# A change to a kernel

A Trainium2 kernel in Tile. Each change is traced through the code before it is run; then its result is given, and at the end why.

## The inputs

From the reference program:

~~~python
D_MODEL = 2048
BATCH = 1
SEQ = 256
DEPTH = 2
N_EVEN = (DEPTH + 1) // 2
N_ODD = DEPTH // 2
A_HEADS = 8
A_DK = 128
A_DV = 128
A_QK = A_HEADS * A_DK
A_WIDTH = A_HEADS * A_DV
B_HEADS = 8
B_DK = 128
B_DV = 128
B_QK = B_HEADS * B_DK
B_WIDTH = B_HEADS * B_DV
CONV_K = 4
CHUNK = 64
EVEN_IN = 2 * A_QK + 2 * A_WIDTH + 2 * B_QK + 2 * B_WIDTH + 2 * B_HEADS
EVEN_OUT = A_WIDTH + B_WIDTH
C_HEADS = 16
C_GROUPS = 4
C_HPG = C_HEADS // C_GROUPS
C_DK = 128
C_DV = 128
C_Q = C_HEADS * C_DK
C_KV = C_GROUPS * C_DK
CMP_LEN = 32
CMP_STRIDE = 16
SEL_BLOCK = 64
N_SEL = 8
WINDOW = 512
Q_BLOCK = 128
SEL_Q_BLOCK = 64
SEL_FORCE = 1e4
ODD_IN = C_Q + 6 * C_KV + 3 * C_HEADS
ODD_OUT = C_HEADS * C_DV
D_FF = -(-8 * D_MODEL // (3 * 256)) * 256
NORM_EPS = 1e-6
NEG_INF = -1e30
kernel_name = 'hybrid_hgrn2_gdn_nsa_sandwich'
_drawn_inputs = setup_inputs
def setup_inputs(seed: int = 0) -> dict:
    key = jax.random.key(seed)
    ks = jax.random.split(key, 20)
    f32 = jnp.float32
    nrm = lambda k, shape: jax.random.normal(k, shape, f32)
    w = lambda k, shape, fan_in: nrm(k, shape) * fan_in ** -0.5
    dt = jnp.exp(jax.random.uniform(ks[6], (N_EVEN, B_HEADS), f32, np.log(1e-3), np.log(1e-1)))
    return {
        'x': nrm(ks[0], (BATCH, SEQ, D_MODEL)),
        'norm_g': 1.0 + 0.05 * nrm(ks[1], (DEPTH, 4, D_MODEL)),
        'ab_w_in': w(ks[2], (N_EVEN, D_MODEL, EVEN_IN), D_MODEL),
        'hgrn_lb_logits': 0.5 * nrm(ks[3], (N_EVEN, A_QK)),
        'gdn_conv_w': w(ks[4], (N_EVEN, CONV_K, 2 * B_QK + B_WIDTH), CONV_K),
        'gdn_a_log': jnp.log(jax.random.uniform(ks[5], (N_EVEN, B_HEADS), f32, 1.0, 16.0)),
        'gdn_dt_bias': dt + jnp.log(-jnp.expm1(-dt)),
        'hgrn_norm_g': 1.0 + 0.05 * nrm(ks[7], (N_EVEN, A_DV)),
        'gdn_norm_g': 1.0 + 0.05 * nrm(ks[8], (N_EVEN, B_DV)),
        'ab_w_out': w(ks[9], (N_EVEN, EVEN_OUT, D_MODEL), EVEN_OUT),
        'nsa_w_in': w(ks[10], (N_ODD, D_MODEL, ODD_IN), D_MODEL),
        'nsa_cmp_pos': 0.1 * nrm(ks[11], (N_ODD, 2, CMP_LEN, C_DK)),
        'nsa_cmp_w1': w(ks[12], (N_ODD, 2, CMP_LEN * C_DK, C_DK), CMP_LEN * C_DK),
        'nsa_cmp_w2': w(ks[13], (N_ODD, 2, C_DK, C_DK), C_DK),
        'nsa_w_out': w(ks[14], (N_ODD, ODD_OUT, D_MODEL), ODD_OUT),
        'ffn_w_gu': w(ks[15], (DEPTH, D_MODEL, 2 * D_FF), D_MODEL),
        'ffn_w_down': w(ks[16], (DEPTH, D_FF, D_MODEL), D_FF),
    }
def setup_inputs(seed=0):
    import zlib
    import numpy as np
    out = dict(_drawn_inputs(seed))
    spreads = {}
    factors = {}
    for name, (base, spread) in spreads.items():
        noise = np.random.default_rng([zlib.crc32(name.encode()), seed]).standard_normal(out[name].shape)
        drawn = base * np.exp(spread * noise) if base else spread * noise
        out[name] = __import__('jax').numpy.asarray(drawn.astype(out[name].dtype))
    for name, factor in factors.items():
        out[name] = (out[name] * factor).astype(out[name].dtype)
    return out
~~~

## The kernel

This version passes the check below. Parts that the changes do not touch are left out, as marked.

~~~python
import math
from contextlib import ExitStack
import numpy as np
import concourse.bass as bass
import concourse.tile as tile
from concourse import mybir
F32 = mybir.dt.float32
F32R = mybir.dt.float32r
I32 = mybir.dt.int32
U8 = mybir.dt.uint8
AF = mybir.ActivationFunctionType
OP = mybir.AluOpType
PSUM = bass.MemoryType.PSUM
DRAM = bass.MemoryType.DRAM
TABLES = {AF.Exp: "natural_log_exp_and_others", AF.Ln: "natural_log_exp_and_others",
          AF.Silu: "silu_and_others", AF.Sigmoid: "sigmoid_and_others"}
P = 128
T = 256
NT = T // P
D = 2048
DT = D // P
H = 8
D_FF = 5632
FT = D_FF // P
F_CUTS = (0, 15, 30, 44)
EPS = 1e-6
KC = 8
GRP = 4
NRAW = 4
NSPLIT = 9
LOOK = 6
AHEAD, MA, RA = 2, 2, 2
WARM = (1, 4, 10, 6)
SLACK = 0.0
SLACK_Q = -0.4
CH = KC * P
BIG = 1e30
NC_HEADS = 16
G = 4
HPG = 4
CMP_LEN = 32
CMP_STRIDE = 16
NCMP = (T - CMP_LEN) // CMP_STRIDE + 1
QSCALE = P ** -0.5
K0 = [0, 1, 2, 3, 8, 9, 10, 11, 12, 13, 4, 5, 14, 15, 6, 7]
LEVELS = (1, 2, 4, 8, 16, 32, 64)
C_ID, C_ONES, C_UC, C_UP, C_SF = range(5)
N_CONST = 5
B = 32
SMALL = [m for m in LEVELS if m < B]
class Clock:
    def __init__(self):
        self.at = dict(tensor=0.0, scalar=0.0, vector=0.0, gpsimd=0.0, sync=0.0)
        self.seen = {}
        self.chain = None
    @staticmethod
    def latency(a, b):
        if a == b == "tensor":
            return 0.0
        if a == "sync":
            return 2.0
        return 0.13 + 0.13 * (a == "tensor") + 0.15 * (b == "tensor")
    @staticmethod
    def span(ap):
        row = ap.ap[0][0]
        lo = ap.offset % row
        return lo, lo + 1 + sum((n - 1) * s for s, n in ap.ap[1:])
    def spend(self, engine, us, reads, writes):
        start = self.at[engine]
        spans = [(self.seen.setdefault(x.name, []), self.span(x), w) for xs, w in ((reads, False), (writes, True)) for x in xs]
        for seen, (lo, hi), write in spans:
            for lo1, hi1, end, by, wrote in seen:
                if lo < hi1 and lo1 < hi and (write or wrote):
                    start = max(start, end + self.latency(by, engine))
        end = self.at[engine] = start + us
        for seen, (lo, hi), write in spans:
            seen[:] = [e for e in seen if not (lo <= e[0] and e[1] <= hi and (write or (e[3] == engine and not e[4])))]
            seen.append((lo, hi, end, engine, write))
        if self.chain is not None:
            self.chain.ready = max(self.chain.ready, end + self.latency(engine, "tensor"))
    def wait(self, t):
        self.at["tensor"] = max(self.at["tensor"], t)
class Chain:
    def __init__(self, clock, steps):
        self.clock, self.steps, self.ready = clock, steps, clock.at["tensor"]
    def step(self):
        outer, self.clock.chain = self.clock.chain, self
        more = next(self.steps, "end") != "end"
        self.clock.chain = outer
        return more
class Timed:
    COST = dict(scalar=(0.1, 0.0009), vector=(0.06, 0.00105), gpsimd=(0.1, 0.0025))
    def __init__(self, engine, name, clock):
        self.engine, self.name, self.clock = engine, name, clock
    def enter(self, op, a, kw):
        if op == "dma_start":
            x, load = (kw["out"], True) if kw["out"].space != DRAM else (kw["in_"], False)
            self.clock.spend("sync", 0.1 + math.prod(x.shape[1:]) / 700, () if load else (x,), (x,) if load else ())
            return
        if op == "preload_act_table_set":
            self.clock.spend(self.name, 1.3, (), ())
            return
        aps = list(enumerate(a)) + list(kw.items())
        writes = [x for k, x in aps if k in (0, "out", "accum_out") and hasattr(x, "ap")]
        reads = [x for k, x in aps if k not in (0, "out", "accum_out") and hasattr(x, "ap")]
        n = math.prod(writes[0].shape[1:])
        if self.name == "tensor":
            passes = 2 if op == "transpose" else 1 if kw["rhs"].dtype == F32R else 4
            us = max(n * passes, 2 * writes[0].shape[0] * min(passes, 2)) / 2400
        else:
            fixed, each = self.COST[self.name]
            us = fixed + n * each * (1.6 if self.name == "gpsimd" and len(reads) < 2 else 1)
        self.clock.spend(self.name, us, reads, writes)
    def __getattr__(self, op):
        f = getattr(self.engine, op)
        def timed(*a, **kw):
            self.enter(op, a, kw)
            return f(*a, **kw)
        return timed
class TimedCore:
    def __init__(self, nc, clock):
        self.nc, self.clock = nc, clock
        for name in clock.at:
            setattr(self, name, Timed(getattr(nc, name), name, clock))
    def __getattr__(self, name):
        return getattr(self.nc, name)
class Weights:
    def __init__(self, nc, raw_pool, hi_pool, lo_pool):
        self.nc, self.raw_pool, self.hi_pool, self.lo_pool = nc, raw_pool, hi_pool, lo_pool
        self.loads = []
        self.items = []
        self.raw, self.there, self.parts = {}, {}, {}
        self.loaded = self.split = self.used = self.live = self.held = 0
    def add(self, src):
        kn, c = src.shape[1], src.shape[2]
        step = max(1, min(kn, CH // 2 // c, KC // 2))
        for k in range(0, kn, step):
            self.items.append((len(self.loads), k, min(step, kn - k), k + step >= kn))
        self.loads.append(src)
    def _load(self):
        src = self.loads[self.loaded]
        n = src.shape[1] * src.shape[2]
        raw = self.raw_pool.tile([P, CH], F32, name="raw", tag="raw")
        self.nc.sync.dma_start(out=raw[:, :n], in_=src.rearrange("p k c -> p (k c)"))
        self.raw[self.loaded], self.there[self.loaded] = raw, self.nc.clock.at["sync"] + 2.0
        self.loaded += 1
        self.live += 1
    def top_up(self, limit=NRAW):
        while self.loaded < len(self.loads) and self.live < limit:
            self._load()
    def _split(self):
        nc, i = self.nc, self.split
        ld, k, kn, last = self.items[i]
        while self.loaded <= ld:
            self._load()
        c = self.loads[ld].shape[2]
        w = self.raw[ld][:, k * c:(k + kn) * c]
        hi = self.hi_pool.tile([P, CH // 2], F32R, name="hi", tag="hi")[:, :kn * c]
        lo = self.lo_pool.tile([P, CH // 2], F32R, name="lo", tag="lo")[:, :kn * c]
        nc.scalar.copy(hi, w)
        nc.vector.tensor_sub(lo, w, hi.bitcast(F32))
        self.parts[i] = (hi, lo)
        self.held += 1
        if last:
            del self.raw[ld]
            self.live -= 1
        self.split += 1
        self.top_up()
    def prepare(self, n):
        while self.split < min(self.used + n, len(self.items)) and self.held < NSPLIT:
            ld = self.items[self.split][0]
            if self.there.get(ld, 1e9) > self.nc.clock.at["scalar"] + 0.5:
                break
            self._split()
    def take(self):
        i = self.used
        while self.split <= i:
            assert self.held < NSPLIT
            self._split()
        self.used += 1
        ld, k, kn, last = self.items[i]
        c = self.loads[ld].shape[2]
        hi, lo = self.parts.pop(i)
        return [(hi[:, j * c:(j + 1) * c], lo[:, j * c:(j + 1) * c]) for j in range(kn)]
    def free(self):
        self.held -= 1
def trunk(tc, I, out, depth=2, parts=("mix", "ffn")):
    clock = Clock()
    nc = TimedCore(tc.nc, clock)
    with ExitStack() as ctx:
        def pool(name, bufs, **kw):
            return ctx.enter_context(tc.tile_pool(name=name, bufs=bufs, **kw))
        cst = pool("cst", 1)
        big = pool("big", 1)
        W = Weights(nc, pool("wraw", NRAW), pool("whi", NSPLIT), pool("wlo", NSPLIT))
        ev = pool("ev", 2)
        psg = pool("psg", 4, space=PSUM)
        psx = pool("psx", 4, space=PSUM)
        ctx.enter_context(tc.manual_schedule())
        plan = []
        soon, queue = [], []
        S = {}
        def start(gens, steps):
            gens.append(Chain(clock, steps))
        def advance(gens, n, always=False):
            slack = SLACK if gens is soon else SLACK_Q
            for g in gens[:n]:
                if always:
                    clock.wait(g.ready - slack)
                if g.ready <= clock.at["tensor"] + slack and not g.step():
                    gens.remove(g)
        def tick():
            advance(soon, len(soon))
            advance(queue, 3)
        def flush(*lists):
            for gens in lists:
                while gens:
                    advance(gens, len(gens) if gens is soon else 3, always=True)
        def pause(n):
            for _ in range(n):
                yield
        def later(n, steps):
            yield from pause(n)
            yield from steps
        live = [0]
        spare, freed = set(), []
        held = {"g": 0, "u": 0}
        def grab(tag):
            while held[tag] >= 2:
                yield
            held[tag] += 1
        def drop(tag):
            held[tag] -= 1
        def ps_tile():
            while live[0] >= 4:
                assert soon
                advance(soon, len(soon), always=True)
            live[0] += 1
            if len(freed) > 3:
                clock.wait(freed.pop(0))
            return psg.tile([P, 2 * T], F32, name="ps", tag="ps")
        def ps_free(ps):
            if id(ps) in spare:
                spare.remove(id(ps))
            else:
                live[0] -= 1
                freed.append(clock.chain.ready if clock.chain else clock.at["vector"])
        px_uses = []
        def px(shape):
            x = psx.tile(shape, F32, name="px", tag="px")
            px_uses.append(clock.seen.setdefault(x[:].name, []))
            return x
        def after(*aps):
            for x in aps:
                lo, hi = clock.span(x)
                for lo1, hi1, end, by, wrote in clock.seen.get(x.name, ()):
                    if wrote and lo < hi1 and lo1 < hi:
                        clock.chain.ready = max(clock.chain.ready, end + clock.latency(by, "tensor"))
            yield
        def room(n):
            while True:
                t = max((e[2] + clock.latency(e[3], "tensor") for uses in px_uses[-4:][:n] for e in uses), default=0.0)
                if t <= clock.at["tensor"] + SLACK_Q:
                    return
                clock.chain.ready = max(clock.chain.ready, t)
                yield
        def call(f, *a):
            plan.append(lambda: f(*a))
        def products(src, xs, done, extra=False):
            kt, m = src.shape[1], src.shape[2]
            KH = KC // 2
# ... lines 272 to 329 left out
        def narrow_weights(src, raw, **kw):
            kt, m = src.shape[1], src.shape[2]
            ws = S["nw"] = [S["mx"].tile([P, kt // 2, 2, m], F32R, name="nw", bufs=2, **kw) for _ in range(2)]
            nc.gpsimd.dma_start(out=raw, in_=src)
            def steps():
                yield from pause(8)
                for i, w in enumerate(ws):
                    x = raw[:, i * kt // 2:(i + 1) * kt // 2]
                    nc.gpsimd.tensor_copy(w[:, :, 0], x)
                    yield
                    nc.gpsimd.tensor_sub(w[:, :, 1], x, w[:, :, 0].bitcast(F32))
                    S["split"] = i + 1
                    yield
# ... lines 343 to 345 left out
            def run():
                ps = px([P, 2 * T])
                spare.add(id(ps))
                while S["split"] < len(S["nw"]):
                    advance(queue, 3, always=True)
                for k in range(kt):
                    w = S["nw"][2 * k // kt][:, k % (kt // 2)]
                    nc.tensor.matmul(ps[:2 * m], lhsT=w.rearrange("p a m -> p (a m)"), rhs=xs(k),
                                     start=k == 0, stop=k == kt - 1)
                    W.prepare(LOOK)
                    tick()
                start(soon, done(ps))
# ... lines 358 to 381 left out
        h = big.tile([P, DT, T], F32, name="h")
        ng = cst.tile([P, 8, DT], F32, name="ng")
        cm = cst.tile([P, N_CONST, P], F32, name="cm")
        mk = cst.tile([P, len(SMALL), B], U8, name="mk")
        idb = cst.tile([P, B], F32, name="idb")
        def load_inputs():
            use_table(AF.Ln)
            z, p = ev.tile([P, T], F32, name="z", tag="sq"), px([P, 2 * T])
            nc.vector.memset(z, 0.0)
            for _ in range(WARM[3]):
                nc.tensor.matmul(p[:, :T], lhsT=z[:, :P], rhs=z, start=True, stop=True)
            nc.sync.dma_start(out=ng, in_=I["ng"])
            for k in range(0, DT, 2):
                nc.sync.dma_start(out=h[:, k:k + 2], in_=I["x"][:, k:k + 2])
                W.top_up(1 + k // 2)
            nc.sync.dma_start(out=cm, in_=I["cm"])
        ident, ones = cm[:, C_ID], cm[:, C_ONES]
        tables = [None]
        def use_table(func):
            if TABLES[func] != tables[0]:
                tables[0] = TABLES[func]
                nc.scalar.preload_act_table_set(tables[0])
        def act(out, in_, func, **kw):
            use_table(func)
            nc.scalar.activation(out, in_, func, **kw)
        def evac(ps, dst, scale=None, m=P):
            c = ev.tile([P, T], F32, name="c", tag="c")
            nc.scalar.copy(c[:m], ps[:m, T:])
            if scale is None:
                nc.vector.tensor_add(dst, c[:m], ps[:m, :T])
            else:
                nc.vector.tensor_add(c[:m], c[:m], ps[:m, :T])
                nc.vector.tensor_mul(dst, c[:m], scale[:m])
            ps_free(ps)
        def split(x, src, scale=None):
            hi, lo = x[..., :T], x[..., T:]
            if scale is None:
                nc.scalar.copy(hi, src)
                nc.vector.tensor_sub(lo, src, hi.bitcast(F32))
            else:
                nc.scalar.activation(hi, src, AF.Copy, scale=scale)
                nc.vector.scalar_tensor_tensor(lo, src, scale, hi.bitcast(F32), op0=OP.mult, op1=OP.subtract)
        eps = cst.tile([P, 1], F32, name="eps")
        nc.gpsimd.memset(eps, EPS)
        def rsqrt(y, src, scale, tag):
            shape = list(y.shape)
            v = ev.tile(shape, F32, name="rv", tag="rv" + tag)
            t = ev.tile(shape, F32, name="rt", tag="rt" + tag)
            act(y, src, AF.Ln, scale=scale, bias=eps)
            act(y, y, AF.Exp, scale=-0.5)
            nc.vector.tensor_scalar(v, src, scale, EPS, op0=OP.mult, op1=OP.add)
            nc.vector.scalar_tensor_tensor(t, v, -0.5, y, op0=OP.mult, op1=OP.mult)
            nc.vector.tensor_mul(t, t, y)
            nc.vector.scalar_tensor_tensor(y, t, 1.5, y, op0=OP.add, op1=OP.mult)
        class Sum:
            def __init__(self):
                self.acc = ev.tile([P, T], F32, name="acc", tag="acc", bufs=1)
                self.n = 0
                self.last = None
            def add(self, src, eng=nc.gpsimd):
                if self.n == 0:
                    nc.scalar.activation(self.acc, src, AF.Square)
                else:
                    sq = ev.tile([P, T], F32, name="sq", tag="sq")
                    nc.scalar.activation(sq, src, AF.Square)
                    if self.n == DT - 1:
                        self.last = sq
                    else:
                        eng.tensor_add(self.acc, self.acc, sq)
                self.n += 1
            def columns(self, p, src, first):
                for t in range(NT):
                    nc.tensor.matmul(p[:, T + t:T + t + 1], lhsT=src[:, t * P:(t + 1) * P], rhs=ones[:, 0:1],
                                     start=first and t == 0, stop=not first and t == NT - 1)
            def rows(self, p, rc):
                for t in range(NT):
                    nc.tensor.matmul(p[:, t * P:(t + 1) * P], lhsT=rc[:, t:t + 1].to_broadcast([P, P]), rhs=ident,
                                     start=True, stop=True)
            def rstd(self):
                p = px([P, 2 * T])
                self.columns(p, self.acc, True)
                self.columns(p, self.last, False)
                rc = ev.tile([P, NT], F32, name="rc", tag="rc")
                yield
                rsqrt(rc, p[:, T:T + NT], 1.0 / D, "n")
                yield
                yield
                self.rows(p, rc)
                self.r = rc, p[:, :T]
        class Operand:
            def __init__(self, j):
                self.xs = big.tile([P, DT, 2 * T], F32R, name="xs", tag="xs")
                self.sum, self.n, self.m, self.j, self.r = Sum(), 0, 0, j, None
            def __call__(self, k):
                while self.n < min(k + AHEAD, DT):
                    n = self.n
                    if n == 0:
                        scaled(0)
                        residual(0)
                        self.m = self.a = 1
                    while self.m < min(n + (MA if self.m < 3 else 5), DT):
                        scaled(self.m)
                        self.m += 1
                    split(self.xs[:, n], h[:, n], ng[:, self.j, n:n + 1])
                    if n == 0 and "m" in S:
                        nc.scalar.copy(S["m"][2], S["m"][1])
                    while self.a < min(n + RA, DT):
                        residual(self.a)
                        self.a += 1
# ... lines 491 to 496 left out
            def rstd(self):
                yield
                yield from self.sum.rstd()
                rc, p = self.sum.r
                r = ev.tile([P, T], F32, name="rn", tag="rn", bufs=1)
                nc.scalar.copy(r, p)
                self.r = rc, r
        def scaled(k):
            if "m" in S:
                m, p, r = S["m"]
                if k < 3:
                    nc.vector.tensor_mul(m[:, k], m[:, k], p)
                else:
                    nc.gpsimd.tensor_mul(m[:, k], m[:, k], r)
        def residual(k):
            if "m" in S:
                nc.vector.tensor_add(h[:, k], h[:, k], S["m"][0][:, k])
        def X(k):
            return S["x"](k)
        def ready():
            while S["x"].r is None:
                yield
        def row():
            return S["x"].r[1]
        def col():
            return S["x"].r[0]
        def new_operand(j):
            S["x"] = Operand(j)
        def warm(p, n):
            for _ in range(n):
                nc.tensor.matmul(p, lhsT=S["idle"][:, 0, :P], rhs=S["idle"][:, 0], start=True, stop=True)
        def end_of_sum(j, first):
# ... lines 529 to 537 left out
            sq = ev.tile([P, T], F32, name="sq", tag="sq")
# ... lines 539 to 541 left out
            rc = ev.tile([P, NT], F32, name="rc", tag="rc")
# ... lines 543 to 548 left out
            S["m"] = S["mt"], p[:, :T], ev.tile([P, T], F32, name="rn", tag="rn", bufs=1)
        def start_sum():
            S["mt"] = big.tile([P, DT, T], F32, name="m", tag="m")
            S["ms"] = Sum()
        def m_done(n, j, first=True, last=True):
            def steps(ps):
# ... lines 555 to 557 left out
                else:
                    t = ev.tile([P, T], F32, name="t", tag="t", bufs=1)
# ... lines 560 to 567 left out
        def out_proj(wide, src, j):
            call(start_sum)
            OS = lambda k: S["os"](k)
            group(wide, OS, [m_done(n, j) for n in range(GRP)], lead=3)
            for n in range(GRP, DT):
                if n < DT - 1:
                    products(src[n], OS, m_done(n, j))
                else:
                    call(use_table, AF.Ln)
                    products(src[n], OS, None)
            call(end_of_sum, j, True)
        def ffn(layer):
            gu, dn = I[f"gu{layer}"], I[f"dn{layer}"]
            A = lambda k: S["act"][:, k]
            def new_act():
                flush(soon)
                S["act"] = S["idle"] = big.tile([P, DT, 2 * T], F32R, name="os", tag="os")
            def gate_done(f):
                def steps(ps):
                    yield from ready()
                    r = row()
                    yield from grab("g")
                    g = S["g", f] = ev.tile([P, T], F32, name="g", tag="g")
                    evac(ps, g, r)
                    yield
                    act(g, g, AF.Silu)
                    yield
                return steps
            def up_done(f, dst):
                def steps(ps):
# ... lines 598 to 600 left out
                    u = ev.tile([P, T], F32, name="u", tag="u")
# ... lines 602 to 632 left out
        def four(ap):
            return ap[:, None, :].to_broadcast([P, 4, P])
        def head_norm(on, dst, g):
            mx = S["mx"]
            ss = mx.tile([P, 4], F32, name="ss", tag="ss", bufs=2)
            rs = mx.tile([P, 4], F32, name="rs", tag="rs", bufs=2)
            for i in range(4):
                junk = ev.tile([P, T], F32, name="sq", tag="sq")
# ... lines 641 to 654 left out
        def four_b(ap):
            return ap[:, None, :].to_broadcast([P, 4, B])
        DIAGONAL = [slice(b, b + B) for b in range(0, P, B)]
        def blocks(m):
            return [(slice(b, b + m), slice(b + m, b + 2 * m)) for b in range(0, P, 2 * m)]
        def open_pool(name):
            S["mctx"] = ExitStack()
            S["mx"] = S["mctx"].enter_context(tc.tile_pool(name=name, bufs=1))
        def close_pool():
            S.pop("mctx").close()
        def even_mixer():
            w = I["w0"]
            E = {}
            def setup():
# ... lines 669 to 671 left out
                E["ar"] = big.tile([P, DT, T], F32, name="ar", tag="m")
                os = E["os"] = S["idle"] = big.tile([P, DT, 2 * T], F32R, name="os", tag="os")
                def operand(k):
                    if ("os", K0[k]) not in E:
                        flush(queue, soon)
                    return os[:, K0[k]]
                S["os"] = operand
                E["small"] = small = mx.tile([P, 64], F32, name="small")
# ... lines 680 to 682 left out
                E["cw"] = mx.tile([P, 24, 4], F32, name="cw")
                nc.gpsimd.dma_start(out=E["cw"], in_=I["cw"])
                E["vi"] = mx.tile([P, NT, H * P], F32, name="vi")
                narrow_weights(I["wba"], E["ar"][:, DT - 1].rearrange("p (k m) -> p k m", m=16), tag="oT")
            def view(i):
                return E["ar"][:, 2 * i:2 * i + 2].rearrange("p a (b c) -> p (a b) c", b=2)
            def w2tile(shape):
                return S["mx"].tile(shape, F32, name="w2", tag="w2", bufs=4)
            def scalars(ps):
# ... lines 692 to 698 left out
                ba = ev.tile([P, T], F32, name="u", tag="u")
# ... lines 700 to 714 left out
                bn = mx.tile([P, NT, 16], F32, name="bn")
# ... lines 716 to 720 left out
                E["beta"] = beta = mx.tile([P, H, NT], F32, name="beta")
                E["ld"] = ld = mx.tile([P, NT, H], F32, name="ld")
                lt = mx.tile([P, NT, H], F32, name="lt")
# ... lines 724 to 746 left out
                E["gcol"] = gcol = mx.tile([P, H, NT], F32, name="gcol")
                E["eb"] = eb = mx.tile([P, H], F32, name="eb")
                E["ea"] = ea = mx.tile([P, 2, H], F32, name="ea")
# ... lines 750 to 755 left out
            def gdn_done(p, hh, j, n):
                def steps(ps):
                    if ("cv", p) not in E:
                        E["cv", p] = S["mx"].tile([P, 2, 3, T], F32, name="a6", tag="a6", bufs=3)
# ... lines 760 to 763 left out
                    z = ev.tile([P, 3 + T], F32, name="z", tag="g")
# ... lines 765 to 778 left out
            def gdn_mix(p):
# ... lines 780 to 803 left out
                sl = mx.tile([P, 8], F32, name="sl", tag="sl", bufs=2)
                rl = mx.tile([P, 2, 2, NT], F32, name="rl", tag="rl", bufs=2)
# ... lines 806 to 818 left out
                cl = mx.tile([P, 5, 2, NT], F32, name="cl", tag="cl", bufs=2)
# ... lines 820 to 936 left out
            def v_done(b):
                def steps(pss):
                    rc = col()
                    for t, ps in enumerate(pss):
                        nc.scalar.activation(E["vi"][:, t, b * 4 * P:(b + 1) * 4 * P], ps, AF.Copy, scale=rc[:, t:t + 1])
                        ps_free(ps)
                    yield
                return steps
            def hgrn_done(p, hh, j):
                def steps(ps):
                    if ("qf", p) not in E:
                        E["qf", p] = S["mx"].tile([P, 3, 2, T], F32, name="a6", tag="a6", bufs=3)
                    evac(ps, E["qf", p][:, j, hh], row())
                    if hh == 1 and j == 0:
                        start(queue, hgrn_mix(p))
                    yield
                return steps
            def hgrn_mix(p):
# ... lines 955 to 966 left out
                ab = S["mx"].tile([P, 4, B], F32, name="ab", tag="ab", bufs=2)
# ... lines 968 to 1032 left out
            def finish(on, h0, g, flag=None):
                if h0 < H:
                    o = E["vi"][:, :, h0 * P:(h0 + 2) * P]
                else:
                    o = S["mx"].tile([P, 2, T], F32, name="oT", tag="oT", bufs=2)
                yield from head_norm(on, o, g)
                E[flag] = False
                E["o", h0] = o
            def gate_done(h0, i):
                def steps(ps):
                    if i == 0:
# ... lines 1044 to 1046 left out
                        E["gs", h0] = S["mx"].tile([P, 2, T], F32, name="gs", tag="gs", bufs=2)
# ... lines 1048 to 1068 left out
            def gdn_proj(p):
                for hh in range(2):
                    for j, blk in enumerate((40, 32, 48)):
                        n = blk + 2 * p + hh
                        if p > 0 or j == 2:
                            products(w[n], X, gdn_done(p, hh, j, n), extra=p + hh == 0)
            def hgrn_proj(p):
                for hh in range(2):
                    for j, blk in ((1, 8), (0, 0)):
                        products(w[blk + 2 * p + hh], X, hgrn_done(p, hh, j))
            def gates(h0):
                n0 = 24 + h0 if h0 < H else 56 + h0 - H
                for i in range(2):
                    products(w[n0 + i], X, gate_done(h0, i))
            def values(b):
                products_nat(I["wi"][b], X, v_done(b))
# ... lines 1085 to 1088 left out
        def odd_mixer():
            w = I["w1"]
            E = {}
            SEG = ((0, 128), (128, 144), (144, 272), (272, 288), (288, 544), (544, 800))
            def setup():
# ... lines 1094 to 1096 left out
                ar = big.tile([P, DT, T], F32, name="ar", tag="m")
                E["vs"] = ar[:, 0:8].rearrange("p (a t b) c -> p a t (b c)", a=2, t=NT)
                E["bias"] = ar[:, 8:16].rearrange("p (i b) c -> p i (b c)", i=2)
                tmp = big.tile([P, 2 * DT, T], F32, name="tmp", tag="os")
# ... lines 1101 to 1103 left out
                E["ds"] = mx.tile([P, 2, 400], F32, name="ds")
                nc.gpsimd.dma_start(out=E["ds"], in_=I["ds"])
                E["sm"] = mx.tile([P, 1 + 2 * CMP_LEN], F32, name="sm")
                nc.gpsimd.dma_start(out=E["sm"], in_=I["sm"])
                E["w2"] = mx.tile([P, 2, P], F32, name="w2c")
                nc.gpsimd.dma_start(out=E["w2"], in_=I["cw2"])
                E["hid"] = mx.tile([P, 2, G, NCMP], F32, name="hid")
                E["kcmp"] = mx.tile([P, G, 16], F32, name="kcmp")
                E["vcmp"] = mx.tile([16, G, P], F32, name="vcmp")
                E["rq"] = mx.tile([P, T], F32, name="rq")
                E["gt"] = mx.tile([P, NC_HEADS, 6], F32, name="gt")
# ... lines 1115 to 1119 left out
            def c_done(a, g):
                def steps(ps):
                    yield from ready()
                    evac(ps, E["kc"][:, a, g], row())
                    E["c", a] = E["c", a] + 1
                return steps
            def load_compress(i):
                nc.gpsimd.dma_start(out=E["cw"][i % 4], in_=I["cw1"][i // 4][:, i % 4 * KC:(i % 4 + 1) * KC])
# ... lines 1128 to 1157 left out
            def second(a, ph):
                hid, w2, kcmp, vcmp = E["hid"], E["w2"], E["kcmp"], E["vcmp"]
                if a == 0:
                    kv = ph[:, 64:64 + G * NCMP]
                    nc.tensor.matmul(kv, lhsT=w2[:, 0], rhs=hid[:, 0], start=True, stop=True)
                    nc.vector.tensor_copy(kcmp[:, :, 0:NCMP], kv.rearrange("p (g j) -> p g j", g=G))
                else:
                    pv = px([P, G, P])
                    for g in range(G):
                        nc.tensor.matmul(pv[:NCMP, g], lhsT=hid[:, 1, g], rhs=w2[:, 1], start=True, stop=True)
                    nc.scalar.copy(vcmp[:NCMP], pv[:NCMP])
                yield
            def gl_done(ps):
# ... lines 1171 to 1174 left out
                gl = ev.tile([P, T], F32, name="u", tag="u")
# ... lines 1176 to 1182 left out
                gn = S["mx"].tile([P, NT, 48], F32, name="gn")
# ... lines 1184 to 1190 left out
            def v_done(a):
                def steps(pss):
                    rc = col()
                    for t, ps in enumerate(pss):
                        nc.scalar.activation(E["vs"][:, a, t], ps, AF.Copy, scale=rc[:, t:t + 1])
                        ps_free(ps)
                    yield
                return steps
            def start_heads():
                flush(soon, queue)
                os = E["os"] = S["idle"] = big.tile([P, DT, 2 * T], F32R, name="os", tag="os")
                def operand(k):
                    if ("os", k) not in E:
                        flush(queue, soon)
                    return os[:, k]
                S["os"] = operand
            def ks_done(g):
                def steps(ps):
                    kk = E["kk", g] = S["mx"].tile([P, 528], F32, name="kk", tag="kk", bufs=2)
                    yield from grab("u")
                    kt = ev.tile([P, T], F32, name="u", tag="u")
                    evac(ps, kt, row())
                    yield
                    nc.gpsimd.tensor_copy(kk[:, 0:P], kt[:, P:])
                    nc.gpsimd.tensor_copy(kk[:, P:2 * P], kt[:, :P])
                    nc.gpsimd.tensor_copy(kk[:, 256:272], E["kcmp"][:, g])
                    drop("u")
                    yield
                return steps
            def kw_done(g):
                def steps(ps):
                    evac(ps, E["kk", g][:, 272:528], row())
                    yield
                return steps
            def q_done(g, pair, i):
                def steps(ps):
                    if i == 0:
                        E["q", g, pair] = S["mx"].tile([P, 2, T], F32, name="q", tag="q", bufs=2)
                    evac(ps, E["q", g, pair][:, i], E["rq"])
                    if i == 0:
                        start(queue, attend(g, pair))
                    else:
                        E["two", g, pair] = True
                    yield
                return steps
            def attend(g, pair):
                mx, kk, q, gt = S["mx"], E["kk", g], E["q", g, pair], E["gt"]
                vs, vcmp, os = E["vs"], E["vcmp"], E["os"]
                pt0 = mx.tile([P, 2, 2, T], F32, name="pt0", tag="pt0", bufs=2)
                pt1 = mx.tile([P, 2, 2, P], F32, name="pt1", tag="pt1", bufs=2)
                ptc = mx.tile([16, 2, T], F32, name="ptc", tag="ptc", bufs=2)
                h0 = HPG * g + 2 * pair
                def bias_of(i):
                    b = E["bias"][:, i, 0:800]
                    nc.gpsimd.tensor_scalar(b, E["ds"].rearrange("p a b -> p (a b)"),
                                            -2.0 ** (-8.0 * (h0 + i + 1) / NC_HEADS), None, op0=OP.mult)
                    return b
                def scores(i):
                    p0 = px([P, 2 * T])
                    nc.tensor.matmul(p0[:, 0:272], lhsT=q[:, i, 0:P], rhs=kk[:, 128:400], start=True, stop=True)
                    nc.tensor.matmul(p0[:, 272:288], lhsT=q[:, i, P:], rhs=kk[:, 256:272], start=True, stop=True)
                    p1 = px([P, 2 * T])
                    nc.tensor.matmul(p1[:, 0:256], lhsT=q[:, i, P:], rhs=kk[:, 0:256], start=True, stop=True)
                    nc.tensor.matmul(p1[:, 256:512], lhsT=q[:, i, P:], rhs=kk[:, 272:528], start=True, stop=True)
                    return p0, p1
                def head(i):
# ... lines 1257 to 1261 left out
                    sc = mx.tile([P, 800], F32, name="sc", tag="sc", bufs=2)
                    st = mx.tile([P, 3, 6], F32, name="st", tag="st", bufs=2)
# ... lines 1264 to 1326 left out
        def write_out():
            m, p, r = S["m"]
            nc.scalar.copy(r, p)
            def some(eng, row, k0, k1):
                eng.tensor_mul(m[:, k0:k1], m[:, k0:k1], row[:, None, :].to_broadcast([P, k1 - k0, T]))
                eng.tensor_add(h[:, k0:k1], h[:, k0:k1], m[:, k0:k1])
                nc.sync.dma_start(out=out[:, k0:k1], in_=h[:, k0:k1])
            for i in range(6):
                some(nc.vector, p, 2 * i, min(2 * i + 2, DT - 5))
                if i < 5:
                    some(nc.gpsimd, r, DT - 5 + i, DT - 4 + i)
# ... lines 1338 to 1361 left out
def _distances():
    t = np.arange(P)[:, None]
    tri = t - np.arange(P)[None, :]
    full = tri + P
    end = np.arange(16)[None, :] * CMP_STRIDE + CMP_LEN - 1
    c0, c1 = t - end, t + P - end
    d = np.concatenate([tri, c0, tri, c1, tri, full, full, tri], 1).astype(np.float32)
    d[d < 0] = BIG
    for c in (128 + NCMP, 272 + NCMP):
        d[:, c] = BIG
    return np.ascontiguousarray(d.reshape(P, 2, 400))
def _tiles(w):
    k, n = w.shape
    return np.ascontiguousarray(w.reshape(k // P, P, n // P, P).transpose(2, 1, 0, 3))
def _wide(w, c):
    k, n = w.shape
    return np.ascontiguousarray(w.reshape(k // P, P, n // c, c).transpose(2, 1, 0, 3))
# ... lines 1379 to 1415 left out
def kernel(**inputs):
# ... lines 1417 to 1420 left out
    aps = {k: nc.dram_tensor("in_" + k, v.shape, mybir.dt.from_np(v.dtype), kind="ExternalInput").ap()
           for k, v in arrays.items()}
    out = nc.dram_tensor("out_h", (P, DT, T), F32, kind="ExternalOutput").ap()
# ... lines 1424 to 1429 left out
~~~

## The check

Each version is built for the chip and then run in the instruction-level simulator with its race detector on. The run must end, and the outputs must be finite and agree with the reference within bounds. A version can fail by a data race, a semaphore race, a deadlock, NaN or inf, wrong values, a read of memory that it has not written, or a refusal by the build. The simulator fills memory that was never written with NaN and refuses most reads of bytes that still belong to an earlier tile. Tile gives a tile its slot at its first write; tiles of one tag take their slots in the order in which the code first writes them, while other ready work may be reordered; a deadlock over slots is found when the kernel is built.

## Change 1, to the kernel above

~~~diff
--- before.py
+++ after.py
@@ -29,7 +29,7 @@
 NRAW = 4
 NSPLIT = 9
 LOOK = 6
-AHEAD, MA, RA = 2, 2, 2
+AHEAD, MA, RA = 2, 3, 2
 WARM = (1, 4, 10, 6)
 SLACK = 0.0
 SLACK_Q = -0.4
~~~

### Trace

1. The diff has one hunk, `AHEAD, MA, RA = 2, 2, 2` → `AHEAD, MA, RA = 2, 3, 2`. Only `MA` moves. Its one printed use is the loop limit in `Operand.__call__`, which decides how early `scaled(self.m)` is issued. Buffers involved are `S["m"]`: the `m` tile, the PSUM row `p[:, :T]`, and the SBUF tile `rn` (tag `rn`, bufs=1). No shape, tag or bufs value changes.

2. Who uses `MA`? `while self.m < min(n + (MA if self.m < 3 else 5), DT):` switches the look-ahead to 5 as soon as `self.m` reaches 3. So `MA` governs only m = 1 and m = 2. The matching engine switch is in `scaled`: `if k < 3:` multiplies on VectorE by `p`; otherwise `nc.gpsimd.tensor_mul(m[:, k], m[:, k], r)`. GpSimd cannot read PSUM, as the Trainium skill states on its PSUM page, which accounts for the SBUF copy `r`.

3. First operand, before any sum has ended: `"m" in S` is false as far as the printed lines go, so `scaled` and `residual` do nothing and the counter change has no effect. `split` reads `h[:, n]` as before. This case is closed by the guard `if "m" in S:`.

4. The next operand, with `S["m"]` set. Old values by hand, at n = 0: `scaled(0)`, `residual(0)`, m = a = 1. Limit 0 + 2 = 2: `scaled(1)`, m = 2, stop. `split` of 0, then `nc.scalar.copy(S["m"][2], S["m"][1])` writes `r`. At n = 1 the limit is 3: `scaled(2)`, m = 3; the limit becomes 6: `scaled(3)`, `scaled(4)`, `scaled(5)` on GpSimd, all after the copy of `r`.

5. New values at n = 0: m = 1, limit 0 + 3 = 3: `scaled(1)`, m = 2. 2 < 3: `scaled(2)`, m = 3. Now `self.m < 3` is false, so the limit is 0 + 5 = 5: 3 < 5 gives `scaled(3)`, then `scaled(4)`, m = 5, stop. These two take the GpSimd branch and read `r`. Only afterwards come `split` of 0 and the ScalarE copy.

6. Is `r` written somewhere earlier? It is made in the closing line of `end_of_sum`: `S["m"] = S["mt"], p[:, :T], ev.tile([P, T], F32, name="rn", tag="rn", bufs=1)`. The tile is created inside that tuple and nothing in the function follows it, so the left-out lines of `end_of_sum` cannot write it. The printed writers under the name `S["m"][2]` are the copy at n == 0 and `nc.scalar.copy(r, p)` in `write_out`; neither precedes `scaled(3)` for this operand. Lines 491 to 496 are left out, but they follow the `residual` loop of the first trip, so they come after the reads too.

7. Could dependency tracking move the copy ahead of the reads? A read is ordered behind writes already traced. Here the copy is traced after the reads, so the pair becomes a write that must follow two reads, and `manual_schedule` is entered as well. The order is therefore read first on every schedule.

8. What do the bytes hold? Tag `rn` has one slot. `Operand.rstd` of the preceding operand made an `rn` tile and filled it by `nc.scalar.copy(r, p)`. The new tile obtains the slot only at its first write, which is the later copy. So `scaled(3)` reads a tile with no contents of its own, over bytes that are either never written for it or still the earlier tile's.

9. Middle and last trips: at n = 1 the limit is 6, so only `scaled(5)` is new; at n = 7, 12; near the end it is capped by DT = 16. From n = 1 on, the sequence equals the old one. `residual(a)` at n = 0 runs for a = 1 only, behind `scaled(1)`. That order holds, and `scaled(2)` on VectorE reads `p`, already written by the row matmuls. No further fault arises here.

10. Weighing: the early `scaled(2)` is harmless by itself, but it carries m to 3 and opens the look-ahead of 5 before `r` exists. That fault occurs with certainty at the first operand that has `S["m"]`. Whether the builder itself objects to a tile read before its first write is not settled by the printed lines; a refusal or a NaN would be other faces of the same read. The forecast is a read of memory never written, or still another tile's.

Verdict before the run: it reads memory that it has not written, or goes out of bounds (chance of passing: 3 in 100).

### Result

The version read memory that it had not written, or went out of bounds.

~~~text
RuntimeError: Attempt to read data for sbuf tensor rn_7376 (id: 1142) accessed memory that's potentially conflicting with
  - rn_486 (line 501, 
~~~

## Why change 1 failed

Another version passed the same check. Against the failing version:

~~~diff
--- before.py
+++ after.py
@@ -29,7 +29,7 @@
 NRAW = 4
 NSPLIT = 9
 LOOK = 6
-AHEAD, MA, RA = 2, 3, 2
+AHEAD, MA, RA = 3, 2, 2
 WARM = (1, 4, 10, 6)
 SLACK = 0.0
 SLACK_Q = -0.4
~~~

`scaled` sends k >= 3 to `nc.gpsimd.tensor_mul(m[:, k], m[:, k], r)`, and `r` is first filled at n == 0 by `nc.scalar.copy(S["m"][2], S["m"][1])`, after the `scaled` loop and `split`. With `MA` = 3 the n == 0 loop runs `scaled(1)` and `scaled(2)`. `self.m` is then 3, the limit becomes 0 + 5, and `scaled(3)` and `scaled(4)` are issued before that copy.

The `rn` tile made in the last line of `end_of_sum` has no write yet. Tag `rn` has `bufs=1`, so its bytes belong to the tile that `Operand.rstd` made under the same tag. The message says so: a read of `rn_7376` conflicts with `rn_486`. The deciding rule, that most reads of bytes still belonging to an earlier tile are refused, comes from the stated check and, for this read, the message; the order comes from the code.

The passing version keeps `MA` at 2: at n == 0 the loop stops at m = 2, and the GpSimd multiplies begin at n == 1, after the copy. That cures it; its `AHEAD` of 3 does not reorder trip 0.

A chip would likely be harmed too: the code orders the read first, so `m[:, 3]` and `m[:, 4]` would be scaled by an older row (not run).

The trace in hindsight. Step 5 decided it, with steps 6 and 8 supplying the missing writer and the single slot. One step is false. Step 9 says "From n = 1 on, the sequence equals the old one": at n = 1 the old code issues `scaled(2)` to `scaled(5)`, the new code only `scaled(5)`, so the two agree from n = 2. The result settles the doubt in step 10: the build did not refuse the early read, and the stated failure was the conflict with an earlier tile. Step 3 rested on printed lines only as to when `S["m"]` is set; the message, naming a second `rn` tile, fits it.

To carry over. When a look-ahead constant is raised, run the first trip by hand and check whether the counter crosses a threshold that switches both limit and engine before the copy which that branch reads has been issued.
